# A change to a kernel

A Trainium2 kernel in raw Bass. Each change is traced through the code before it is run; then its result is given, and at the end why.

## The inputs

From the reference program:

~~~python
D_MODEL = 2048
BATCH = 1
SEQ = 1024
DEPTH = 1
MEM_LEN = 256
MIX_WIDTH = D_MODEL
A_WIDTH = MIX_WIDTH // 2
A_HEAD_DIM = 128
A_HEADS = A_WIDTH // A_HEAD_DIM
CONV_K = 5
CHUNK = 64
B_WIDTH = MIX_WIDTH // 4
B_HEAD_DIM = 64
B_Q_HEADS = B_WIDTH // B_HEAD_DIM
B_KV_HEADS = B_Q_HEADS // 4
WINDOW = 128
C_WIDTH = MIX_WIDTH // 4
C_HEADS = 4
C_HEAD_DIM = C_WIDTH // C_HEADS
ROPE_THETA = 10000.0
EPS = 1e-6
IN_SIZES = (A_WIDTH, A_WIDTH, A_WIDTH, A_WIDTH, A_HEADS, A_HEADS, A_HEADS, A_HEADS,
            B_WIDTH, B_KV_HEADS * B_HEAD_DIM, B_KV_HEADS * B_HEAD_DIM, B_WIDTH,
            C_WIDTH, C_WIDTH)
IN_WIDTH = sum(IN_SIZES)
kernel_name = "hybrid_deltanet_swa_sink_memxattn_layer"
F32 = jnp.float32
_drawn_inputs = setup_inputs
def setup_inputs(seed: int = 0) -> dict:
    key = jax.random.key(seed)
    ks = jax.random.split(key, 20)
    nrm = lambda k_, shape: jax.random.normal(k_, shape, F32)
    x = nrm(ks[0], (BATCH, SEQ, D_MODEL))
    mem = nrm(ks[1], (BATCH, MEM_LEN, D_MODEL))
    norm_w = 1.0 + 0.02 * nrm(ks[2], (DEPTH, D_MODEL))
    w_in = nrm(ks[3], (DEPTH, D_MODEL, IN_WIDTH)) * D_MODEL ** -0.5
    conv_w_a = nrm(ks[4], (DEPTH, CONV_K, 3 * A_WIDTH)) * CONV_K ** -0.5
    a_log_fwd = jnp.log(jax.random.uniform(ks[5], (DEPTH, A_HEADS), F32, 1.0, 16.0))
    a_log_bwd = jnp.log(jax.random.uniform(ks[6], (DEPTH, A_HEADS), F32, 1.0, 16.0))
    dt_f = jnp.exp(jax.random.uniform(ks[7], (DEPTH, A_HEADS), F32, jnp.log(1e-3), jnp.log(1e-1)))
    dt_b = jnp.exp(jax.random.uniform(ks[8], (DEPTH, A_HEADS), F32, jnp.log(1e-3), jnp.log(1e-1)))
    dt_bias_fwd = dt_f + jnp.log(-jnp.expm1(-dt_f))
    dt_bias_bwd = dt_b + jnp.log(-jnp.expm1(-dt_b))
    o_norm_a = 1.0 + 0.02 * nrm(ks[9], (DEPTH, A_HEAD_DIM))
    q_norm_b = 1.0 + 0.02 * nrm(ks[10], (DEPTH, B_HEAD_DIM))
    k_norm_b = 1.0 + 0.02 * nrm(ks[11], (DEPTH, B_HEAD_DIM))
    sink_b = 0.5 * nrm(ks[12], (DEPTH, B_Q_HEADS))
    mem_norm_w = 1.0 + 0.02 * nrm(ks[13], (DEPTH, D_MODEL))
    w_mem_kv = nrm(ks[14], (DEPTH, D_MODEL, 2 * C_WIDTH)) * D_MODEL ** -0.5
    q_norm_c = 1.0 + 0.02 * nrm(ks[15], (DEPTH, C_HEAD_DIM))
    k_norm_c = 1.0 + 0.02 * nrm(ks[16], (DEPTH, C_HEAD_DIM))
    w_out = nrm(ks[17], (DEPTH, MIX_WIDTH, D_MODEL)) * MIX_WIDTH ** -0.5
    return {"x": x, "mem": mem, "norm_w": norm_w, "w_in": w_in, "conv_w_a": conv_w_a,
            "a_log_fwd": a_log_fwd, "a_log_bwd": a_log_bwd, "dt_bias_fwd": dt_bias_fwd,
            "dt_bias_bwd": dt_bias_bwd, "o_norm_a": o_norm_a, "q_norm_b": q_norm_b,
            "k_norm_b": k_norm_b, "sink_b": sink_b, "mem_norm_w": mem_norm_w,
            "w_mem_kv": w_mem_kv, "q_norm_c": q_norm_c, "k_norm_c": k_norm_c, "w_out": w_out}
def setup_inputs(seed=0):
    import zlib
    import numpy as np
    out = dict(_drawn_inputs(seed))
    spreads = {}
    factors = {'norm_w': 4.548,
     'o_norm_a': 22.56,
     'q_norm_b': 22.415,
     'k_norm_b': 23.25,
     'sink_b': 8.0,
     'mem_norm_w': 8.0,
     'q_norm_c': 8.0,
     'k_norm_c': 8.0}
    for name, (base, spread) in spreads.items():
        noise = np.random.default_rng([zlib.crc32(name.encode()), seed]).standard_normal(out[name].shape)
        drawn = base * np.exp(spread * noise) if base else spread * noise
        out[name] = __import__('jax').numpy.asarray(drawn.astype(out[name].dtype))
    for name, factor in factors.items():
        out[name] = (out[name] * factor).astype(out[name].dtype)
    return out
~~~

## The kernel

This version passes the check below. Parts that the changes do not touch are left out, as marked.

~~~python
from contextlib import ExitStack
import numpy as np
import concourse.bass as bass
from concourse import mybir
ALU = mybir.AluOpType
ACT = mybir.ActivationFunctionType
AX_X = mybir.AxisListType.X
F32 = mybir.dt.float32
F32R = mybir.dt.float32r
P = 128
D_MODEL, SEQ, MEM_LEN = 2048, 1024, 256
KT = D_MODEL // P
HALF = 512
NH = SEQ // HALF
A_HEADS, CONV_K, PAD = 8, 5, 2
CHUNK = 128
NC = SEQ // CHUNK
# ... lines 18 to 28 left out
T_CQ = T_GATE + 1
TILES = T_CQ + 4
LEVELS = (2, 4, 8, 16, 32, 64)
class Names:
# ... lines 33 to 35 left out
    def sb(self, name, shape, dt=F32):
        return self.stack.enter_context(self.nc.sbuf_tensor(self.prefix + name, shape, dt))
    def ps(self, name, shape, dt=F32):
        return self.stack.enter_context(self.nc.psum_tensor(self.prefix + name, shape, dt))
    def sem(self, name):
        self.sems.append(self.nc.alloc_semaphore(name=self.prefix + name))
        return self.sems[-1]
# ... lines 43 to 46 left out
def front_stage(nc, c, args, x_hi, x_lo, proj, kv_scratch, gate_rows, cols, stored):
# ... lines 48 to 55 left out
    with ExitStack() as stack:
# ... lines 57 to 60 left out
        conv, res = n.sb("conv", [P, SEQ]), n.sb("res", [P, 2, SEQ])
# ... lines 62 to 81 left out
        s_kv, s_kst, s_ksq, s_ksum, s_kroot, s_kr, s_kn = (
            n.sem(x) for x in ("s_kv", "s_kst", "s_ksq", "s_ksum", "s_kroot", "s_kr", "s_kn"))
        s_acc, s_taken, s_tap, s_th, s_res = (n.sem(x) for x in ("s_acc", "s_taken", "s_tap", "s_th", "s_res"))
        s_st, s_left = n.sem("s_st"), n.sem("s_left")
        s_nst, g_in, g_x, g_a, g_reset, g_rows, g_st, g_tr, g_cols = (
            n.sem(x) for x in ("s_nst", "g_in", "g_x", "g_a", "g_reset", "g_rows", "g_st", "g_tr", "g_cols"))
# ... lines 88 to 107 left out
        def _(sp):
# ... lines 109 to 154 left out
            for b in range(2):
                sp.wait_ge(s_lo, STEPS * 4 + MEM_UNITS + b - 3)
                load(TILES - 1 + MEM_TILES, b)
# ... lines 158 to 163 stand in the diff
        @block.gpsimd
        def _(pool):
            pool.sem_inc(s_left, LEFT0)
            pool.dma_start(taps[:], args["conv_w"]).then_inc(s_taps, 16)
            for j in range(2):
                pool.memset(padded[:, j, 0:PAD], 0.0).then_inc(s_margin, 1)
                pool.memset(padded[:, j, PAD + SEQ:], 0.0).then_inc(s_margin, 1)
# ... lines 171 to 188 left out
            def store(i, first, pair, kinds, convs, ths):
                for j, kind in enumerate(kinds):
                    if kind in "pg":
                        pool.wait_ge(s_taken, first * 2 + (2 * j + 2))
# ... lines 193 to 199 stand in the diff
                    pool.wait_ge(s_st, first * 16 + 16 * (j + 1))
                    pool.sem_inc(s_left, 1)
                    if kind == "g":
                        resets()
            each_step(pool, store)
        @block.tensor
        def _(pe):
# ... lines 207 to 264 left out
            with pe.Fori(1, 12) as i:
                for j in range(4):
                    t = i * 4 + j
                    tile(i, j, t, lambda: pe.wait_ge(s_taken, t * 2 - 6))
            for j in range(3):
                t = 48 + j
                tile(48, j, t, lambda: pe.wait_ge(s_taken, t * 2 - 6))
# ... lines 272 to 281 left out
        def _(act):
# ... lines 283 to 335 left out
            def step(i, first, pair, kinds, convs, ths):
                for j, kind in enumerate(kinds):
# ... lines 338 to 348 left out
                    elif kind == "z":
                        act.wait_ge(s_taken, t * 2 + 2)
                        act.wait_ge(s_left, t + (LEFT0 - 1))
                        act.activation(res[:, parity], padded[:, parity, PAD:PAD + SEQ], ACT.Tanh,
                                       scale=0.5).then_inc(s_th, 1)
# ... lines 354 to 357 left out
        def _(dve):
# ... lines 359 to 437 left out
            def step(i, first, pair, kinds, convs, ths):
# ... lines 439 to 441 left out
                for j, kind in enumerate(kinds):
# ... lines 443 to 448 left out
                    for h in range(NH):
# ... lines 450 to 453 left out
                        dve.tensor_tensor(body[:, bass.ts(h, HALF)], acc[:, bank + h], rstd[:, bass.ts(h, HALF)],
                                          ALU.mult).then_inc(s_taken, 1)
                    if kind == "c":
                        done = (convs + kinds[:j].count("c")) * CONV_K
                        dve.wait_ge(s_taken, t * 2 + 2)
# ... lines 459 to 473 left out
                    elif kind != "p":
                        dve.wait_ge(s_th, ths + (j + 1 - kinds[:j].count("p")))
                        dve.wait_ge(s_taken, t * 2 + 2)
                        dve.scalar_tensor_tensor(res[:, parity], res[:, parity], 1.0, body, ALU.add,
                                                 ALU.mult).then_inc(s_res, 1)
            each_step(dve, step)
            for half in range(2):
                dve.wait_ge(g_tr, half + 1)
                for group in range(4):
                    src = acc[:, 6 + half].rearrange("p (n r) -> p r n", r=P)[:, 32 * group:32 * group + A_HEADS, :]
# ... lines 484 to 486 left out
def delta_stage(nc, c, proj, gate_rows, cols, args, mixed, stored, kv_scratch, early):
    NT = 2 * NC
    with ExitStack() as stack:
        n = Names(nc, stack, "dl_")
        qk, v, z = n.sb("qk", [P, 2, SEQ]), n.sb("v", [P, SEQ]), n.sb("z", [P, 2, SEQ])
        grow = n.sb("grow", [P, 2, SEQ])
        dec, root = n.sb("dec", [P, NT, P]), n.sb("root", [P, 2, SEQ])
        k_rows, v_rows = n.sb("k_rows", [P, NC, P]), n.sb("v_rows", [P, 2, NC, P])
        hc = n.sb("hc", [P, 4, NC])
        negc, egc, kdc = (n.sb(x, [P, 2, NC]) for x in ("negc", "egc", "kdc"))
        glast, cdec = n.sb("glast", [P, 2, NC]), n.sb("cdec", [P, 2, 2, NC])
        mt, wt = n.sb("mt", [P, NT, P]), n.sb("wt", [P, NT, P])
        d, zz = wt[:, 0:NC], wt[:, NC:NT]
# ... lines 500 to 506 stand in the diff
        l_qk, l_v, l_g, l_z, l_on, l_neg, l_mask = (n.sem(x) for x in ("l_qk", "l_v", "l_g", "l_z", "l_on", "l_neg", "l_mask"))
        e_sq, e_nm, e_rt, e_ex, e_hat = (n.sem(x) for x in ("e_sq", "e_nm", "e_rt", "e_ex", "e_hat"))
        e_hc, e_ec, e_gl, e_dif = (n.sem(x) for x in ("e_hc", "e_ec", "e_gl", "e_dif"))
        e_neg, e_dec, e_eg, e_qd = (n.sem(x) for x in ("e_neg", "e_dec", "e_eg", "e_qd"))
        e_tr, e_rows, e_scaled = (n.sem(x) for x in ("e_tr", "e_rows", "e_scaled"))
        e_qk, e_pt, e_g, e_mt, e_d1 = (n.sem(x) for x in ("e_qk", "e_pt", "e_g", "e_mt", "e_d1"))
        e_both = n.sem("e_both")
# ... lines 514 to 521 stand in the diff
        a_t = [n.sem(f"a_t{i}") for i in range(2)]
        a_sq, a_sum, a_ln, a_rq = (n.sem(x) for x in ("a_sq", "a_sum", "a_ln", "a_rq"))
        k_raw, k_two = v[:], k_rows[:].rearrange("p a n -> p (a n)")
        k_pad, rq = early["k_pad"], early["rq"]
# ... lines 526 to 531 left out
        def heads(slot):
            for h in range(A_HEADS):
                slot(h, h % 2, h < A_HEADS - 1, h > 0)
        def after_first(h):
            return h > 0
# ... lines 537 to 548 left out
        def _(sp):
            def tiles(h, j, k=1):
                return proj[bass.ds(h * 4 + j, k)].rearrange("a p n -> p a n")
            def load(h, parity, again):
# ... lines 553 to 561 left out
                sp.dma_start(v[:], proj[bass.ds(h * 4 + 2, 1)].rearrange("a p n -> p (a n)")).then_inc(l_v, 16)
            def load_z(h, parity, again):
                if again:
                    sp.wait_ge(l_z, h * 16)
                    sp.wait_ge(f_res, h - 1)
                sp.dma_start(z[:, parity], proj[bass.ds(h * 4 + 3, 1)].rearrange("a p n -> p (a n)")).then_inc(l_z, 16)
# ... lines 568 to 571 left out
            sp.dma_start(onorm[:], args["o_norm"]).then_inc(l_on, 16)
            def early_loads():
                for name in ("cos", "sin", "window", "qw", "kw", "cw", "sink", "rot", "half_ones", "pair_ones"):
                    sp.dma_start(early[name][:], args[name]).then_inc(a_c, 16)
                sp.dma_start(early["kvt"][:], kv_scratch).then_inc(a_c, 16)
                for part, tile in ((0, T_BQ), (4, T_CQ)):
                    sp.dma_start(early["q_in"][:, 0, part:part + 4],
                                 proj[tile:tile + 4, :, 0:P].rearrange("a p n -> p a n")).then_inc(a_c, 16)
            def early_tile(i):
                if i >= 2:
                    sp.wait_ge(a_sq, i - 1)
                sp.dma_start(qk[:, i % 2], proj[T_BQ + i if i < 4 else T_CQ + i - 4]).then_inc(a_t[i % 2], 16)
            def early_first():
                sp.wait_ge(e_tr, A_HEADS * 4)
                sp.dma_start(k_raw, proj[T_BK]).then_inc(a_k, 16)
                sp.wait_ge(e_g, A_HEADS * 4)
                sp.wait_ge(e_qd, A_HEADS * 4)
                early_tile(0)
                early_tile(1)
            def slot(h, parity, more, before):
                if more:
                    load(h + 1, 1 - parity, True)
                    load_z(h + 1, 1 - parity, before)
                else:
                    early_first()
                if before:
                    store(h - 1)
                if h == 1:
                    sp.wait_ge(stored, 16)
                    early_loads()
                if not more:
                    for i in range(2, 8):
                        early_tile(i)
            def store(h):
# ... lines 606 to 614 stand in the diff
                act.wait_ge(l_qk, g * 16 + 16)
                act.wait_ge(e_hat, g * 2 + E0)
                for j in (1, 0):
                    act.activation(root[:, j], qk[:, j], ACT.Square).then_inc(e_sq, 1)
            def roots(g, j):
                for half in range(2):
                    act.wait_ge(e_nm, g * 4 + (2 * (1 - j) + half + 1))
                    act.activation(root[:, j, bass.ts(half, HALF)], pp[:, half], ACT.Ln,
                                   bias=c["eps4"][:, 0:1]).then_inc(e_rt, 1)
                act.wait_ge(e_rt, g * 4 + (2 * (1 - j) + 2))
                act.activation(root[:, j], root[:, j], ACT.Exp, scale=-0.5).then_inc(e_ex, 1)
# ... lines 626 to 631 left out
            def decays(g, first, count):
                for tile in range(first, first + count):
# ... lines 634 to 636 left out
                    act.activation(dec[:, tile], dec[:, tile], ACT.Exp,
                                   bias=negc[:, direction, chunk:chunk + 1]).then_inc(e_dec, 1)
# ... lines 639 to 643 left out
            def key_rows(g):
                if after_first(g):
                    act.wait_ge(e_scaled, g * 4)
                for half in range(2):
                    act.wait_ge(e_tr, g * 4 + (half + 1))
                    act.activation(k_rows[:, 4 * half:4 * half + 4], pp[:, half].rearrange("p (a n) -> p a n", n=P),
                                   ACT.Copy).then_inc(e_rows, 1)
            def value_rows(g, parity):
                if after_first(g - 1):
                    act.wait_ge(s_o, g * NC - NC)
                for half in range(2):
                    act.wait_ge(e_tr, g * 4 + (half + 3))
                    act.activation(v_rows[:, parity, 4 * half:4 * half + 4],
                                   pp[:, half].rearrange("p (a n) -> p a n", n=P), ACT.Copy, scale=0.5).then_inc(e_rows, 1)
# ... lines 658 to 664 stand in the diff
                for half in range(2):
                    act.wait_ge(f_nm, f * 2 + (half + 1))
                    act.activation(osq[:, bass.ts(half, HALF)], pp[:, half], ACT.Ln, scale=1.0 / P,
# ... lines 668 to 673 stand in the diff
                    act.activation(as_blocks(d[:, 2 * b:2 * b + 2].rearrange("p a n -> p (a n)"), LEVELS[L - 1]),
                                   alternating(ring[:, b], 2 * P, 2 * P, LEVELS[L - 1]), ACT.Copy).then_inc(s_tl, 1)
            def take_w(h):
                for b in range(4):
                    act.wait_ge(s_w, h * 4 + (b + 1))
                    act.activation(wt[:, 4 * b:4 * b + 4], ring[:, b].rearrange("p (a n) -> p a n", n=P),
                                   ACT.Copy, scale=-1.0).then_inc(s_wd, 1)
            def early_square(i):
                act.wait_ge(a_t[i % 2], 16 * (i // 2 + 1))
# ... lines 683 to 695 stand in the diff
                                   bias=c["eps"][:, 0:1]).then_inc(a_kln, 1)
                act.wait_ge(a_kln, 2)
                act.activation(k_two, k_two, ACT.Exp, scale=-0.5).then_inc(a_kroot, 1)
                for i in range(2, 5):
                    early_square(i)
                act.wait_ge(a_unit, 1)
                act.wait_ge(a_c, 16 * 13)
                act.activation(k_two, k_raw, ACT.Copy, scale=early["kw"][:, 0:1]).then_inc(a_kn, 1)
                for i in range(5, 8):
                    early_square(i)
            def early_rotation():
                for half in range(2):
                    act.wait_ge(a_rot, half + 1)
                    act.activation(k_raw[:, bass.ts(half, HALF)], pp[:, 1], ACT.Copy).then_inc(a_turned, 1)
                act.wait_ge(a_sum, 8)
                sums = norms.rearrange("p (b t) -> p b t", t=12)
                act.activation(rq[:, :, 0:8], sums[:, :, 0:8], ACT.Ln, bias=c["eps64"][:, 0:1]).then_inc(a_ln, 1)
# ... lines 713 to 730 stand in the diff
                    row_exps(g)
                if more:
                    value_rows(g, q)
                    decays(g, 0, 5)
                if more:
                    decays(g, 5, 5)
                else:
                    early_norms()
                take_t(h)
                if more:
                    decays(g, 10, 6)
                take_w(h)
                if not more:
                    early_rotation()
            squares(0)
            for j in (1, 0):
                for half in range(2):
                    act.wait_ge(e_nm, 2 * (1 - j) + half + 1)
                    act.activation(root[:, j, bass.ts(half, HALF)], pp[:, half] if j else ring[:, half], ACT.Ln,
                                   bias=c["eps4"][:, 0:1]).then_inc(e_rt, 1)
            for j in (1, 0):
                act.wait_ge(e_rt, 2 * (1 - j) + 2)
                act.activation(root[:, j], root[:, j], ACT.Exp, scale=-0.5).then_inc(e_ex, 1)
# ... lines 754 to 756 left out
            for which, dst in enumerate((k_rows, v_rows[:, 0])):
                for half in range(2):
                    act.wait_ge(e_tr, 2 * which + half + 1)
                    act.activation(dst[:, 4 * half:4 * half + 4], po[:, half].rearrange("p (a n) -> p a n", n=P),
                                   ACT.Copy, scale=0.5 if which else 1.0).then_inc(e_rows, 1)
# ... lines 762 to 765 left out
        def _(pool):
            def neg_rows(g):
                pool.wait_ge(l_g, g * 16 + 16)
                if after_first(g):
                    pool.wait_ge(e_mt, g * 4 + M0)
                    pool.wait_ge(e_pt, g * 4)
                else:
                    pool.wait_ge(l_neg, 16)
                for direction in range(2):
                    pool.tensor_tensor(dec[:, direction * NC:(direction + 1) * NC],
                                       grow[:, direction].rearrange("p (a n) -> p a n", n=P),
                                       neg[:, direction, None, :].to_broadcast([P, NC, P]), ALU.add).then_inc(e_neg, 1)
            def decayed_queries(g, parity):
                pool.wait_ge(e_eg, g * 2 + 2)
                pool.wait_ge(e_hat, g * 2 + (E0 + 2))
                if after_first(g - 1):
                    pool.wait_ge(s_o, g * NC - NC)
                for direction in range(2):
                    pool.tensor_tensor(qd[:, parity, direction * NC:(direction + 1) * NC],
                                       qk[:, 0].rearrange("p (a n) -> p a n", n=P),
                                       grow[:, direction].rearrange("p (a n) -> p a n", n=P), ALU.mult).then_inc(e_qd, 2)
            def scaled_rows(g, parity):
                pool.wait_ge(e_rows, g * 4 + 2)
                pool.wait_ge(e_ec, g * 3 + 3)
                for dst, src, scale in ((kbe, k_rows, egc), (kd, k_rows, kdc)):
                    for direction in range(2):
                        pool.tensor_tensor(dst[:, parity, direction * NC:(direction + 1) * NC], src[:],
                                           scale[:, direction, :, None].to_broadcast([P, NC, P]),
                                           ALU.mult).then_inc(e_scaled, 1)
            def first_inverse(g, parity):
                halves = [slice(direction * NC, (direction + 1) * NC) for direction in range(2)]
                for direction, half in enumerate(halves):
                    pool.wait_ge(e_mt, g * 4 + (M0 + 2 * direction + 2))
                    pool.tensor_tensor(dt[:, parity, half], mt[:, half],
                                       one_level[:, direction, None, :].to_broadcast([P, NC, P]), ALU.mult).then_inc(e_d1, 1)
                pool.wait_ge(e_d1, g * 4 + 2)
                for half in halves:
# ... lines 803 to 818 stand in the diff
            pool.wait_ge(a_c, 16 * 13)
            pool.wait_ge(a_turned, 2)
            pool.tensor_tensor(k_raw, k_raw, early["sin"][:], ALU.mult).then_inc(a_prod, 1)
            pool.tensor_tensor(k_two, k_two, early["cos"][:], ALU.mult).then_inc(a_prod, 1)
            pool.wait_ge(a_prod, 2)
            pool.wait_ge(a_pad, 1)
            pool.tensor_tensor(k_pad[:, P:P + SEQ], k_raw, k_two, ALU.add).then_inc(a_pad, 1)
        @block.vector
        def _(dve):
            dve.sem_inc(e_hat, E0)
            dve.sem_inc(e_mt, M0)
            def columns(g):
                dve.wait_ge(l_g, g * 16 + 16)
                if after_first(g):
# ... lines 833 to 840 left out
                dve.tensor_tensor(negc[:], hc[:, 2:4], hc[:, 0:2], ALU.subtract).then_inc(e_dif, 1)
                dve.wait_ge(e_dif, g * 2 + 1)
                dve.tensor_tensor(kdc[:], glast[:], negc[:], ALU.add).then_inc(e_dif, 1)
# ... lines 844 to 865 left out
            def turn(h, parity, level, b):
                if level == 0:
                    dve.wait_ge(e_d1, h * 4 + 4)
                else:
                    dve.wait_ge(s_id, h * LZ + (4 * (level - 1) + b + 1))
                dve.transpose(d[:, 2 * b:2 * b + 2].rearrange("p a n -> p (a n)"),
                              rows_d(parity, 2 * b, 2, level)).then_inc(s_td, 1)
            def take_i(h, parity, level, b):
# ... lines 874 to 890 stand in the diff
                                ring[:, t % 2, 0:2 * P].rearrange("p (a n) -> p a n", n=P)).then_inc(s_vd, 1)
                if t == NC - 1:
                    return
# ... lines 894 to 906 left out
            def slot(h, parity, more, before):
                g, q = h + 1, 1 - parity
                for b in range(4):
                    turn(h, parity, 0, b)
                for level in range(L):
                    for b in range(4):
                        take_z(h, level, b)
                    if more and level == 0:
                        columns(g)
                    if more and level == 1:
                        unit(g, 1)
                    for b in range(4):
                        take_i(h, parity, level, b)
                        if b > 0 and level + 1 < L - 1:
                            turn(h, parity, level + 1, b - 1)
                    if level + 1 < L - 1:
# ... lines 923 to 930 stand in the diff
                    matrix(g, 1)
                for t in range(NC):
                    scan_step(h, parity, t)
                    if more and t == 1:
                        matrix(g, 2)
                        matrix(g, 3)
# ... lines 937 to 940 left out
                dve.tensor_tensor(pt[:, 0, tiles], pp[:, b % 2].rearrange("p (a n) -> p a n", n=P),
                                  dec[:, tiles], ALU.mult).then_inc(e_pt, 1)
# ... lines 943 to 948 stand in the diff
                dve.wait_ge(e_dec, 4 * b + 4)
                dve.scalar_tensor_tensor(mt[:, tiles], ring[:, 2 + b % 2].rearrange("p (a n) -> p a n", n=P), -1.0,
# ... lines 951 to 954 left out
            for direction in range(2):
                half = slice(direction * NC, (direction + 1) * NC)
                dve.wait_ge(e_mt, M0 + 2 * direction + 2)
                dve.tensor_tensor(dt[:, 0, half], mt[:, half],
                                  one_level[:, direction, None, :].to_broadcast([P, NC, P]), ALU.mult).then_inc(e_d1, 1)
            dve.tensor_tensor(mt[:, 0:NC], mt[:, 0:NC], mt[:, NC:NT], ALU.add).then_inc(e_both, 1)
            for direction in range(2):
                half = slice(direction * NC, (direction + 1) * NC)
                dve.wait_ge(e_d1, direction + 1)
                dve.tensor_tensor(dt[:, 0, half], dt[:, 0, half],
# ... lines 965 to 971 stand in the diff
                for half in range(2):
                    pe.wait_ge(e_sq, g * 2 + (1 - j + 1))
# ... lines 974 to 978 left out
                    pe.matmul(pp[:, half], c["ones"][:], root[:, j, bass.ts(half, HALF)],
                              start=True, stop=True).then_inc(e_nm, 1)
            def to_rows(g, which, before):
                if which == 0:
                    pe.wait_ge(e_hat, g * 2 + (E0 + 2))
                    if before is not None:
                        pe.wait_ge(f_rt, before * 2 + 2)
# ... lines 986 to 994 left out
            def queries_keys(g):
                for half in range(2):
                    pe.wait_ge(e_rows, g * 4 + (half + 3))
                    for i in range(4):
                        cols_ = bass.ts(4 * half + i, P)
# ... lines 1000 to 1002 left out
            def keys_keys(g):
                for half in range(2):
                    pe.wait_ge(e_pt, g * 4 + (2 * half + 2))
                    for i in range(4):
                        cols_ = bass.ts(4 * half + i, P)
# ... lines 1008 to 1010 left out
            def end_sums(f, bank_free, count):
                pe.wait_ge(bank_free, count)
                for half in range(2):
                    pe.wait_ge(f_sq, f * 2 + (half + 1))
                    pe.matmul(pp[:, half], c["ones"][:], osq[:, bass.ts(half, HALF)],
                              start=True, stop=True).then_inc(f_nm, 1)
# ... lines 1017 to 1089 left out
            def early_sums(i):
# ... lines 1091 to 1094 left out
                for b in range(NC):
                    cols_ = slice(12 * b + 2 * i, 12 * b + 2 * i + 2) if i < 4 else slice(12 * b + 4 + i, 12 * b + 5 + i)
# ... lines 1097 to 1115 left out
            def slot(h, parity, more, before):
                g, q = h + 1, 1 - parity
                for level in range(L):
                    for b in range(4):
                        products_z(h, level, b)
                    if not more and level >= 2:
                        early_sums(2 * level - 4)
                        if level == 2:
                            early_key_sums(0)
                    if more and level == 0:
                        norm_sums(g, 1)
                    if more and level == 2:
                        to_rows(g, 0, h - 1 if before else None)
                    if more and level == 4:
                        queries_keys(g)
                    if before and level == 1:
                        if more:
                            end_sums(h - 1, e_rt, g * 4 + 4)
                        else:
                            end_sums(h - 1, e_mt, A_HEADS * 4 + M0)
                    for b in range(4):
                        products_i(h, parity, level, b)
                    if more and level == 0:
                        norm_sums(g, 0)
                    if more and level == 2:
                        to_rows(g, 1, None)
                    if not more and level >= 2:
                        early_sums(2 * level - 3)
                        if level == 2:
                            early_key_sums(1)
                    if level == L - 2:
                        for b in range(4):
                            transposes(h, parity, b)
                for b in range(4):
                    products_w(h, parity, b)
                if more:
                    keys_keys(g)
                else:
                    early_rotate(0)
                for t in range(NC):
                    scan_step(h, parity, t)
                    if not more and t == 1:
                        early_rotate(1)
# ... lines 1159 to 1164 left out
            for half in range(2):
                for i in range(4):
                    cols_ = bass.ts(4 * half + i, P)
                    last = pe.matmul(ring[:, 2 + half, bass.ts(i, P)], qk[:, 1, cols_], qk[:, 1, cols_],
# ... lines 1169 to 1171 left out
            for half in range(2):
                pe.wait_ge(e_rt, half + 1)
                for i in range(4):
                    cols_ = bass.ts(4 * half + i, P)
                    last = pe.matmul(pp[:, half, bass.ts(i, P)], qk[:, 1, cols_], qk[:, 0, cols_],
# ... lines 1177 to 1179 left out
            for which, rows in enumerate((qk[:, 1], v[:])):
                for half in range(2):
                    if which:
                        pe.wait_ge(e_rows, half + 1)
                    for i in range(4):
                        last = pe.transpose(po[:, half, bass.ts(i, P)], rows[:, bass.ts(4 * half + i, P)], ident[:])
                    last.then_inc(e_tr, 1)
            heads(slot)
# ... lines 1188 to 1194 stand in the diff
    with ExitStack() as stack:
        n = Names(nc, stack, "at_")
        cos, sin, window, kvt, k_pad, rq, q_in, qw, cw_, rot = (
            early[x] for x in ("cos", "sin", "window", "kvt", "k_pad", "rq", "q_in", "qw", "cw", "rot"))
        rot_q, qcos, v_in, nsink = (n.sb("rot_q", [P, P]), n.sb("qcos", [P, SEQ]), n.sb("v_in", [P, SEQ]),
                                    n.sb("nsink", [P, 2, 4]))
        v_rows = n.sb("v_rows", [P, BLK + 2, P])
        mem_v = n.sb("mem_v", [P, 2, HALF])
# ... lines 1203 to 1206 left out
        prob = n.sb("prob", [P, 2, SEQ])
# ... lines 1208 to 1210 left out
        ps = n.ps("ps", [P, 2, 2, HALF])
        tp, po, px = n.ps("tp", [P, 2, HALF]), n.ps("po", [P, HALF]), n.ps("px", [P, HALF])
        l_v, l_q, l_z = (n.sem(x) for x in ("l_v", "l_q", "l_z"))
        p_zero, p_w = n.sem("p_zero"), n.sem("p_w")
        k_v, k_vd, k_mt, k_mk = (n.sem(x) for x in ("k_v", "k_vd", "k_mt", "k_mk"))
        b_rot, b_q, b_mem = (n.sem(x) for x in ("b_rot", "b_q", "b_mem"))
        b_s, b_a, b_m, b_n, b_e, b_es, b_d, b_p = (
            n.sem(x) for x in ("b_s", "b_a", "b_m", "b_n", "b_e", "b_es", "b_d", "b_p"))
        b_t, b_td, b_o, b_res = (n.sem(x) for x in ("b_t", "b_td", "b_o", "b_res"))
        st_b, st_c = n.sem("st_b"), n.sem("st_c")
# ... lines 1221 to 1231 left out
        def _(sp):
            sp.dma_start(v_in[:], proj[T_BV]).then_inc(l_v, 16)
            def load(h, parity):
                if after(h, 1):
                    sp.wait_ge(l_z, h * 32)
# ... lines 1237 to 1246 left out
                sp.dma_start(z_in[:, parity, 0:4], proj_block(T_BZ, h)).then_inc(l_z, 16)
                sp.dma_start(z_in[:, parity, 4:8], proj_block(T_CZ, h)).then_inc(l_z, 16)
            load(0, 0)
            def store(h):
                sp.wait_ge(b_res, h * 2 + 1)
                sp.dma_start(mixed[A_HEADS:A_HEADS + 4, :, bass.ds(h * P, P)].rearrange("a p n -> p a n"),
                             out_b[:]).then_inc(st_b, 16)
                sp.wait_ge(b_res, h * 2 + 2)
                sp.dma_start(mixed[A_HEADS + 4:A_HEADS + 8, :, bass.ds(h * P, P)].rearrange("a p n -> p a n"),
                             out_c[:]).then_inc(st_c, 16)
            def slot(h, parity, more, w):
                if more:
                    load(h + 1, 1 - parity)
                if h > 0:
# ... lines 1261 to 1266 stand in the diff
        def _(pool):
            pool.memset(v_rows[:, 0], 0.0).then_inc(p_zero, 1)
            pool.memset(v_rows[:, BLK + 1], 0.0).then_inc(p_zero, 1)
        @block.scalar
        def _(act):
            for m in range(2):
                act.wait_ge(k_mt, m + 1)
                act.activation(mem_v[:, m], ps[:, 1, m], ACT.Copy).then_inc(k_mk, 1)
            for half in range(2):
                act.wait_ge(k_v, half + 1)
                act.activation(v_rows[:, 1 + 4 * half:5 + 4 * half], tp[:, half].rearrange("p (a n) -> p a n", n=P),
                               ACT.Copy).then_inc(k_vd, 1)
# ... lines 1279 to 1295 left out
            def take_t(h, u):
# ... lines 1297 to 1300 left out
                for i in range(2):
                    act.wait_ge(b_t, h * 10 + (2 * u + i + 1))
                    if u < LAST:
                        act.activation(pt_b[:, h % 2, :, i, u], tp[:, i, 0:W].rearrange("p (a n) -> p a n", n=P),
                                       ACT.Copy).then_inc(b_td, 1)
                    else:
                        act.activation(pt_c[:, i], tp[:, i].rearrange("p (a n) -> p a n", n=P),
                                       ACT.Copy).then_inc(b_td, 1)
            def slot(h, parity, more, w):
                for u in range(U):
                    if u < LAST:
                        exps(h, u + 1, (parity + u + 1) % 2, parity)
                    elif more:
                        exps(h + 1, 0, (parity + U) % 2, 1 - parity)
                    take_t(h, u)
# ... lines 1316 to 1318 left out
        def _(dve):
            dve.tensor_scalar(rot_q[:], rot[:], qw[:, 0:1], None, ALU.mult).then_inc(p_w, 1)
            dve.tensor_scalar(qcos[:], cos[:], qw[:, 0:1], None, ALU.mult).then_inc(p_w, 1)
            dve.tensor_scalar(nsink[:], early["sink"][:], -1.0, None, ALU.mult).then_inc(p_w, 1)
            dve.wait_ge(p_w, 3)
            def queries(h, parity):
# ... lines 1325 to 1334 left out
                dve.tensor_tensor(q_tmp[:], px[:].rearrange("p (a n) -> p a n", n=P),
                                  sin[:, None, at].to_broadcast([P, 4, P]), ALU.mult).then_inc(b_q, 1)
# ... lines 1337 to 1387 left out
            def slot(h, parity, more, w):
                for u in range(U):
                    if u < LAST:
                        maxima(h, u + 1, (parity + u + 1) % 2, w)
                    elif more:
                        maxima(h + 1, 0, (parity + U) % 2, NEXT_WINDOW(h))
                    probabilities(h, u, (parity + u) % 2)
                    if h > 0 and u == 1:
                        results(h - 1, 1 - parity, 0)
                    if more and u == 1:
                        queries(h + 1, 1 - parity)
                    if h > 0 and u == 3:
                        results(h - 1, 1 - parity, 1)
# ... lines 1401 to 1408 left out
        def _(pe):
# ... lines 1410 to 1481 left out
            def slot(h, parity, more, w):
                for u in range(U):
                    if u + AHEAD < U:
                        scores(h, u + AHEAD, (parity + u) % 2, parity)
                    elif more:
                        scores(h + 1, u + AHEAD - U, (parity + u) % 2, 1 - parity)
                    transposes(h, u, (parity + u) % 2)
                    if h > 0 and u == 0:
                        window_values(h - 1)
                    if more and u == 1:
                        rotate(h + 1, 1 - parity)
                    if h > 0 and u == 2:
                        memory_values(h - 1)
# ... lines 1495 to 1506 left out
def output_stage(nc, c, mixed, w_out, x, out):
    FT, QUART = D_MODEL // P, 4
    NQ, NS, GROUP = FT // QUART, D_MODEL // HALF, 4
    with ExitStack() as stack:
# ... lines 1511 to 1514 left out
        res, x_in = n.sb("res", [P, GROUP, HALF]), n.sb("x_in", [P, GROUP, HALF])
# ... lines 1516 to 1649 left out
def program(nc, args, out):
    proj = nc.dram_tensor("proj_scratch", (TILES, P, SEQ), F32, kind=args.get("kind", "Internal")).ap()
    kv_scratch = nc.dram_tensor("kv_scratch", (P, 8, MEM_LEN), F32, kind="Internal").ap()
    gate_rows = nc.dram_tensor("gate_rows", (2, A_HEADS, SEQ), F32, kind="Internal").ap()
    mixed = nc.dram_tensor("mixed_scratch", (D_MODEL // P, P, SEQ), F32, kind=args.get("kind", "Internal")).ap()
    with ExitStack() as stack:
        n = Names(nc, stack, "c_")
        c = {"ones": n.sb("ones", [P, P])}
        values = {"one": 1.0, "eps": EPS, "eps4": 4 * EPS, "eps64": 64 * EPS, "eps128": 128 * EPS}
# ... lines 1659 to 1667 left out
        cols = n.sb("cols", [P, 4, A_HEADS, NC])
        c["ident"] = n.sb("ident", [P, P])
        stored = n.sem("stored")
        with ExitStack() as held:
            x_hi = held.enter_context(nc.sbuf_tensor("x_hi", [P, KT, SEQ], F32R))
            x_lo = held.enter_context(nc.sbuf_tensor("x_lo", [P, KT, SEQ], F32R))
            front_stage(nc, c, args, x_hi, x_lo, proj, kv_scratch, gate_rows, cols, stored)
        shapes = {"neg": [P, 2, P], "level1": [P, 2, P], "masks": [P, len(LEVELS), P]}
        for name in shapes:
            c[name] = n.sb(name, shapes[name])
# ... lines 1678 to 1688 stand in the diff
    row, col = np.meshgrid(np.arange(P), np.arange(P), indexing="ij")
    f = np.float32
# ... lines 1691 to 1701 left out
    half = B_DIM // 2
# ... lines 1703 to 1709 left out
    angle = inv[np.arange(P) % half][:, None] * np.arange(SEQ, dtype=f)[None, :]
# ... lines 1711 to 1758 left out
def kernel(**inputs):
# ... lines 1760 to 1763 left out
    args = {k: nc.dram_tensor("in_" + k, a.shape, mybir.dt.from_np(a.dtype), kind="ExternalInput").ap()
# ... lines 1765 to 1769 left out
~~~

## The check

Each version is built for the chip and then run in the instruction-level simulator with its race detector on. The run must end, and the outputs must be finite and agree with the reference within bounds. A version can fail by a data race, a semaphore race, a deadlock, NaN or inf, wrong values, a read of memory that it has not written, or a refusal by the build. The simulator fills memory that was never written with NaN and refuses most reads of bytes that still belong to an earlier tile. The race detector takes semaphore waits and drains, with what follows from them, as order. Queue order serves between TensorE's matmuls and transposes, except in the row-tile case below; on another engine it does not order a compute instruction's write after an earlier compute instruction's read, whatever the distance. It also counts as data races, when nothing orders them, two engines on one PSUM bank and 32-partition quadrant, reads included; two matmuls from different row tiles of one tiling mode into one bank and quadrant; and two Pool instructions in which different Q7 cores both read or both write the same 16 partitions, the cores being counted from each operand's start partition. A wait on an engine's compute instruction covers its earlier compute instructions. Most reads of SBUF or PSUM bytes last written under another tensor's name are refused, padding included.

## Change 1, to the kernel above

~~~diff
--- before.py
+++ after.py
@@ -158,6 +158,8 @@
             sp.wait_ge(g_rows, 2)
             for group in range(2):
                 sp.dma_start(gate_rows[group], gate_sums[32 * group:32 * group + A_HEADS, :]).then_inc(g_st, 16)
+            sp.wait_ge(s_taken, TILES * 2)
+            sp.dma_start(proj[TILES - 1], res[:, 0]).then_inc(stored, 16)
             sp.wait_ge(g_st, 32)
             sp.wait_ge(s_kst, 64)
             sp.wait_ge(s_nst, 16)
@@ -193,7 +195,6 @@
                     else:
                         pool.wait_ge(s_res, ths + (j + 1 - kinds[:j].count("p") + RES0))
                     if isinstance(first, int) and first + j == TILES - 1:
-                        pool.dma_start(proj[first + j], res[:, j % 2]).then_inc(stored, 16)
                         return
                     pool.dma_start(proj[bass.ds(first + j, 1)].rearrange("a p n -> p (a n)"),
                                    gate_raw if kind == "g" else res[:, j % 2]).then_inc(s_st, 16)
@@ -500,7 +501,7 @@
         dt, pt = n.sb("dt", [P, 2, NT, P]), n.sb("pt", [P, 2, NT, P])
         kd, kbe, qd = (n.sb(x, [P, 2, NT, P]) for x in ("kd", "kbe", "qd"))
         vnew, state = n.sb("vnew", [P, 2, 2, P]), n.sb("state", [P, 2, 2, P])
-        osq, fin = n.sb("osq", [P, SEQ]), n.sb("fin", [P, SEQ])
+        osq, fin = n.sb("osq", [P, SEQ]), early["fin"]
         onorm = n.sb("onorm", [P, 1])
         ring, pp, po = n.ps("ring", [P, 4, HALF]), n.ps("pp", [P, 2, HALF]), n.ps("po", [P, 2, HALF])
         masks, neg, one_level, ident = c["masks"], c["neg"], c["level1"], c["ident"]
@@ -514,8 +515,8 @@
         s_t, s_tl, s_td, s_z, s_zd, s_i, s_id = (n.sem(x) for x in ("s_t", "s_tl", "s_td", "s_z", "s_zd", "s_i", "s_id"))
         s_w, s_wd, s_vn, s_vd, s_s, s_sd, s_o = (
             n.sem(x) for x in ("s_w", "s_wd", "s_vn", "s_vd", "s_s", "s_sd", "s_o"))
-        f_sq, f_nm, f_rt, f_rc, f_x, f_res, f_st = (
-            n.sem(x) for x in ("f_sq", "f_nm", "f_rt", "f_rc", "f_x", "f_res", "f_st"))
+        f_sq, f_nm, f_rt, f_rc, f_x, f_n, f_half, f_res, f_st = (
+            n.sem(x) for x in ("f_sq", "f_nm", "f_rt", "f_rc", "f_x", "f_n", "f_half", "f_res", "f_st"))
         a_c, a_k, a_ksq, a_ksum, a_kln, a_kroot, a_unit, a_kn, a_turned, a_rot, a_pad, a_prod = (
             n.sem(x) for x in ("a_c", "a_k", "a_ksq", "a_ksum", "a_kln", "a_kroot", "a_unit", "a_kn", "a_turned",
                                "a_rot", "a_pad", "a_prod"))
@@ -606,9 +607,10 @@
                 sp.wait_ge(f_res, h + 1)
                 sp.dma_start(mixed[bass.ds(h, 1)].rearrange("a p n -> p (a n)"), fin[:]).then_inc(f_st, 16)
             heads(slot)
-            store(A_HEADS - 1)
             sp.wait_ge(a_c, 16 * 13)
-            sp.wait_ge(f_st, 16 * A_HEADS)
+            sp.wait_ge(f_st, 16 * A_HEADS - 16)
+            sp.wait_ge(f_res, A_HEADS)
+            sp.dma_start(mixed[A_HEADS - 1], fin[:]).then_inc(stored, 16)
         @block.scalar
         def _(act):
             def squares(g):
@@ -658,7 +660,7 @@
             def end_squares(f):
                 act.wait_ge(s_o, f * NC + NC)
                 if after_first(f):
-                    act.wait_ge(f_x, f * 2)
+                    act.wait_ge(f_n, f)
                 for half in range(2):
                     act.activation(osq[:, bass.ts(half, HALF)], po[:, half], ACT.Square).then_inc(f_sq, 1)
             def end_roots(f):
@@ -668,6 +670,13 @@
                                    bias=c["eps"][:, 0:1]).then_inc(f_rt, 1)
                 act.wait_ge(f_rt, f * 2 + 2)
                 act.activation(osq[:], osq[:], ACT.Exp, scale=-0.5).then_inc(f_rc, 1)
+            def end_take(f):
+                act.wait_ge(f_half, 1)
+                if after_first(f):
+                    act.wait_ge(f_st, f * 16)
+                for half in range(2):
+                    act.activation(fin[:, bass.ts(half, HALF)], po[:, half], ACT.Copy,
+                                   scale=onorm[:, 0:1]).then_inc(f_x, 1)
             def take_t(h):
                 for b in range(4):
                     act.wait_ge(s_t, h * 4 + (b + 1))
@@ -683,13 +692,14 @@
                 if i >= 2:
                     act.wait_ge(a_sum, i - 1)
                 act.activation(root[:, i % 2], qk[:, i % 2], ACT.Square).then_inc(a_sq, 1)
-            def early_norms():
+            def early_squares():
                 act.wait_ge(a_k, 16)
                 act.wait_ge(e_scaled, A_HEADS * 4)
                 act.activation(k_two, k_raw, ACT.Square).then_inc(a_ksq, 1)
                 act.wait_ge(e_hat, 2 * A_HEADS + E0)
                 early_square(0)
                 early_square(1)
+            def early_norms():
                 for half in range(2):
                     act.wait_ge(a_ksum, half + 1)
                     act.activation(k_two[:, bass.ts(half, HALF)], pp[:, 1], ACT.Ln, scale=1.0 / B_DIM,
@@ -713,18 +723,22 @@
                 act.activation(rq[:, :, 8:12], sums[:, :, 8:12], ACT.Ln, bias=c["eps128"][:, 0:1]).then_inc(a_ln, 1)
                 act.wait_ge(a_ln, 2)
                 act.activation(rq[:], rq[:], ACT.Exp, scale=-0.5).then_inc(a_rq, 1)
+                act.activation(negc[:, 0, 0:1], c["one"][:, 0:1], ACT.Ln)
             def slot(h, parity, more, before):
                 g, q = h + 1, 1 - parity
                 if more:
                     squares(g)
                 if before:
                     end_squares(h - 1)
+                if not more:
+                    early_squares()
                 if more:
                     roots(g, 1)
                 if more:
                     roots(g, 0)
                 if before:
                     end_roots(h - 1)
+                    end_take(h - 1)
                 if more:
                     key_rows(g)
                     column_exps(g, q)
@@ -803,16 +817,28 @@
                     pool.tensor_tensor(dt[:, parity, half], dt[:, parity, half],
                                        ident[:, None, :].to_broadcast([P, NC, P]), ALU.add).then_inc(e_d1, 1)
                 pool.tensor_tensor(mt[:, 0:NC], mt[:, 0:NC], mt[:, NC:NT], ALU.add).then_inc(e_both, 1)
-            def prepare(g, parity):
-                neg_rows(g)
-                decayed_queries(g, parity)
-                scaled_rows(g, parity)
-                first_inverse(g, parity)
             neg_rows(0)
             pool.wait_ge(stored, 16)
+            pool.wait_ge(e_d1, 4)
             decayed_queries(0, 0)
             scaled_rows(0, 0)
-            heads(lambda h, parity, more, before: prepare(h + 1, 1 - parity) if more else None)
+            def end(f, parity):
+                pool.wait_ge(f_rc, f + 1)
+                pool.wait_ge(f_x, f * 2 + 2)
+                pool.tensor_tensor(fin[:], fin[:], osq[:], ALU.mult).then_inc(f_n, 1)
+                pool.wait_ge(f_n, f + 1)
+                pool.wait_ge(l_z, f * 16 + 16)
+                pool.tensor_tensor(fin[:], fin[:], z[:, parity], ALU.mult).then_inc(f_res, 1)
+            def slot(h, parity, more, before):
+                if more:
+                    neg_rows(h + 1)
+                if before:
+                    end(h - 1, 1 - parity)
+                if more:
+                    decayed_queries(h + 1, 1 - parity)
+                    scaled_rows(h + 1, 1 - parity)
+                    first_inverse(h + 1, 1 - parity)
+            heads(slot)
             pool.memset(k_pad[:], 0.0).then_inc(a_pad, 1)
             pool.wait_ge(a_kroot, 1)
             pool.tensor_tensor(k_raw, k_raw, k_two, ALU.mult).then_inc(a_unit, 1)
@@ -874,17 +900,6 @@
                 dve.wait_ge(s_i, h * LZ + (4 * level + b + 1))
                 left = left_d(parity, 2 * b, 2, level)
                 dve.tensor_tensor(left, as_blocks(ring[:, b, 0:2 * P], LEVELS[level]), left, ALU.add).then_inc(s_id, 1)
-            def end(f, parity):
-                dve.wait_ge(l_on, 16)
-                if after_first(f):
-                    dve.wait_ge(f_st, f * 16)
-                dve.wait_ge(f_rc, f + 1)
-                for half in range(2):
-                    dve.scalar_tensor_tensor(fin[:, bass.ts(half, HALF)], po[:, half], onorm[:, 0:1],
-                                             osq[:, bass.ts(half, HALF)], ALU.mult, ALU.mult).then_inc(f_x, 1)
-                dve.wait_ge(f_x, f * 2 + 2)
-                dve.wait_ge(l_z, f * 16 + 16)
-                dve.scalar_tensor_tensor(fin[:], fin[:], 0.5, z[:, parity], ALU.mult, ALU.mult).then_inc(f_res, 1)
             def scan_step(h, parity, t):
                 dve.wait_ge(s_vn, h * NC + (t + 1))
                 dve.tensor_copy(vnew[:, t % 2],
@@ -923,8 +938,6 @@
                         turn(h, parity, level + 1, 3)
                     if more and level == 1:
                         unit(g, 0)
-                    if before and level == 2:
-                        end(h - 1, q)
                 if more:
                     attention(g, q)
                     matrix(g, 0)
@@ -943,6 +956,8 @@
             columns(0)
             unit(0, 1)
             unit(0, 0)
+            dve.wait_ge(l_on, 16)
+            dve.tensor_scalar(onorm[:], onorm[:], 0.5, None, ALU.mult).then_inc(f_half, 1)
             for b in range(4):
                 tiles = slice(4 * b, 4 * b + 4)
                 dve.wait_ge(e_g, 2 * (b % 2) + 2)
@@ -965,7 +980,18 @@
                                   ident[:, None, :].to_broadcast([P, NC, P]), ALU.add).then_inc(e_d1, 1)
             first_attention(3)
             heads(slot)
-            end(A_HEADS - 1, 1)
+            f, parity = A_HEADS - 1, (A_HEADS - 1) % 2
+            dve.wait_ge(f_half, 1)
+            dve.wait_ge(l_z, f * 16 + 16)
+            dve.wait_ge(f_st, f * 16)
+            dve.wait_ge(s_o, f * NC + NC)
+            for half in range(2):
+                cols_ = bass.ts(half, HALF)
+                dve.scalar_tensor_tensor(fin[:, cols_], po[:, half], onorm[:, 0:1], z[:, parity, cols_],
+                                         ALU.mult, ALU.mult).then_inc(f_x, 1)
+            dve.wait_ge(f_x, f * 2 + 2)
+            dve.wait_ge(f_rc, f + 1)
+            dve.scalar_tensor_tensor(fin[:], fin[:], 1.0, osq[:], ALU.mult, ALU.mult).then_inc(f_res, 1)
         @block.tensor
         def _(pe):
             def norm_sums(g, j):
@@ -1188,7 +1214,7 @@
             pe.wait_ge(a_ln, 2)
             pe.wait_ge(a_turned, 2)
             end_sums(A_HEADS - 1, f_rt, 2 * (A_HEADS - 1))
-def attention_stage(nc, c, proj, early, mixed):
+def attention_stage(nc, c, proj, early, mixed, stored):
     BLK, W = SEQ // P, 3 * P
     U = 5
     LAST = U - 1
@@ -1261,6 +1287,7 @@
                     store(h - 1)
             blocks(slot)
             store(BLK - 1)
+            sp.wait_ge(stored, 32)
             sp.wait_ge(st_b, 16 * BLK)
             sp.wait_ge(st_c, 16 * BLK)
         @block.gpsimd
@@ -1678,11 +1705,11 @@
         BLK = SEQ // P
         held = ExitStack()
         early = {name: held.enter_context(nc.sbuf_tensor("e_" + name, shape, F32)) for name, shape in (
-            ("k_pad", [P, SEQ + 2 * P]), ("rq", [P, BLK, 12]), ("cos", [P, SEQ]), ("sin", [P, SEQ]),
+            ("fin", [P, SEQ]), ("k_pad", [P, SEQ + 2 * P]), ("rq", [P, BLK, 12]), ("cos", [P, SEQ]), ("sin", [P, SEQ]),
             ("window", [P, 3, 3 * P]), ("kvt", [P, 8, MEM_LEN]), ("q_in", [P, 2, 8, P]), ("qw", [P, 1]), ("kw", [P, 1]),
             ("cw", [P, 1]), ("sink", [P, 2, 4]), ("rot", [P, P]), ("half_ones", [P, 2]), ("pair_ones", [P, P]))}
         delta_stage(nc, c, proj, gate_rows, cols, args, mixed, stored, kv_scratch, early)
-        attention_stage(nc, c, proj, early, mixed)
+        attention_stage(nc, c, proj, early, mixed, stored)
         held.close()
         output_stage(nc, c, mixed, args["w_out"], args["x"], out)
 def shape_constants():
~~~

### Trace

**Step 1. The hunks in order.**
- Front SP: waits `s_taken` at `TILES * 2`, then stores `res[:, 0]` to `proj[TILES - 1]`, `stored` +16. Front Pool: the same store is removed.
- `fin` becomes `early["fin"]`, 4096 bytes per partition. New semaphores `f_n` and `f_half`.
- Delta SP: the last `fin` store increments `stored`, with `f_st` waited only to 112.
- ACT: `end_squares` waits `f_n`; new `end_take` copies `po` into `fin`; `early_squares` is split out and moved ahead of `end_roots`; an `Ln` goes to `negc[:, 0, 0:1]`.
- Pool: waits `e_d1` at 4; new `end` and a new slot order.
- DVE: `end` is removed from the slot; `onorm` is halved; a written-out ending for head 7 reads `po`, `z` and `osq`.
- Attention: SP waits `stored` at 32. `early` gains `fin`.

**Step 2. The moved front store.** The constants printed give `TILES = T_CQ + 4`, and PE's last tiles are `t = 48 + j` for j in 0..2, so `TILES` is 51. The last tile is t = 50, j = 0 in Pool's `store`, so `res[:, j % 2]` was `res[:, 0]`: the same buffer. Tiles 47 to 50 are the four C query tiles, and the store branch for plain kinds waited on `s_taken` at 50*2 + 2 = 102, which equals `TILES * 2`. SP's new wait is 102 as well. SP has already issued `load(TILES - 1 + MEM_TILES, b)`, so no load of tile 50 is held behind this wait.

**Step 3. Can delta overwrite `res` while the store is in flight?** `fin` now sits ahead of `qk`, so every delta tensor up to `osq` moves by 4096 bytes. The exact address of `res` depends on left-out lines. `pool.wait_ge(stored, 16)` still precedes writes to `kd`, `kbe` and `qd`. Of the tensors after them, `vnew`, `state` and `osq` are written from the scan onward. If the shift puts `pt[:, 1]` there, its first write is `attention(1)`. That follows `queries_keys(1)`, which waits on `e_rows`; ACT's `key_rows(1)` before it waits `e_scaled` at 4, which Pool supplies after `stored`. No printed write slips ahead.

**Step 4. `stored` at 16 and 32.** The second increment is issued by SP after `f_res` reaches 8. SP itself waited for 16 in slot 1, and Pool's chain to head 6 also lies behind its own wait. The values 16 and 32 therefore come from one DMA each. `early["fin"]` stays allocated until `held.close()`, and attention's SP waits for 32 first.

**Step 5. ACT, Pool and SP for middle heads.** Take slot 1, f = 0. ACT squares `po` (`f_sq` 2), reaches `f_rc` 1, then `end_take(0)` waits `f_half` 1 and raises `f_x` to 2. Pool waits `f_rc` 1 and `f_x` 2, multiplies, sets `f_n` 1, waits for it, and waits `l_z` 16; `f_res` becomes 1. SP then stores and gives `f_st` 16.
Take slot 4, f = 3. `end_squares` needs `f_n` 3, so `osq` is free. `end_take` needs `f_st` 48, so `fin` is free.
Slot 7, f = 6, gives `f_res` 7 and `f_st` 112, which matches the `16 * A_HEADS - 16` wait. Is there a cycle with `load_z`? In slot h it waits `f_res` at h, which comes from `end(h-1)`; of SP's work that needs `store(h-2)`, already issued in slot h-1, and loads issued ahead of this wait. No cycle.

**Step 6. Pool's `e_d1` wait.** DVE raises `e_d1` to 4 from `e_mt` and its own products. These need `neg_rows(0)`, which Pool issued earlier, and do not visibly need `e_qd` or `e_scaled`. No printed cycle is formed.

**Step 7. `early_squares` before `end_roots(6)`.** Its waits, `a_k` 16, `e_scaled` 32 and `e_hat`, are fed by work for head 7 done in slot 6. However, `a_ksq` used to follow ACT's reads of `pp` in `end_roots(6)` and now precedes them. PE's key sums go to `pp[:, 1]`, since `early_norms` reads that bank. Whether `early_key_sums` has another wait on `f_rt` stands in left-out lines, so this place stays open.

**Step 8. `negc` and `onorm`.** ACT's write to `negc` follows its reads in `decays(7)`: those raise `e_dec`, which DVE's matrices consume on the way to the transposes that `take_t(7)` waits for. `onorm` is halved after `l_on` 16, and `end_take` waits `f_half`. The factor one half for `z` moves correctly into `onorm`.

**Step 9. The last head on DVE.** The removed `end` waited `f_rc` at f + 1 before it read `po`. The new order is `f_half` 1, `l_z` 128, `f_st` 112, `s_o` 64, then two `scalar_tensor_tensor` instructions reading `po[:, 0]` and `po[:, 1]`. Only afterwards comes `dve.wait_ge(f_rc, f + 1)`.
Who else reads `po` for head 7? PE ends with `end_sums(A_HEADS - 1, ...)`, whose `f_sq` waits are 15 and 16. Those increments come from `end_squares(7)`: ACT waits `s_o` 64 and `f_n` 7, then runs `Square` on `po[:, 0]` and `po[:, 1]`. The call stands in a left-out line, but `f_sq` 16 and `f_rc` 8 cannot otherwise be reached.

**Step 10. Does anything order those two readers?** `s_o` 64 orders both after PE's writes and releases both together. `f_n` 7 and `f_st` 112 concern head 6 only. DVE does not wait on `f_sq` 15 or 16 before its reads. ACT does not wait on `f_x` 15 or 16: `end_squares` lost its `f_x` wait, and an older unseen wait for 16 there would have deadlocked the passing kernel, where `f_x` came after `f_rc`.
The Trainium skill's page on PSUM says that ScalarE and VectorE collide on one bank and quadrant even when both only read. Both instructions span all 128 partitions of the same two banks. Disjoint banks at one moment would be timing, not order.

**Step 11. What follows.** Arithmetically the ending is right: `fin` is `po` times half `onorm` times `z`, then times `osq`, and the second multiply waits `f_x` 16 and `f_rc` 8. So the fault is the unordered pair of PSUM reads, not a value. Middle heads avoid it because ACT performs both reads of `po`.

**Step 12. Weighing.** The ACT and DVE reads of `po` for head 7 are unordered on every schedule. The `pp` question of step 7 is only possible, and would be of the same class. No hang, refusal or unwritten read precedes them in the printed lines. The forecast is a data race: a PSUM bank conflict on `po` at the end of the delta stage.

Verdict before the run: it fails with a data race (chance of passing: 6 in 100).

### Result

The version failed with a data race.

~~~text
PsumBankConflict: PSUM bank conflict (core 0): Activation READ(dl_po) and the earlier DVE READ(dl_po) both use PSUM bank 6, partitions 0-31, and nothing orders them: the earlier instruction is DVE instruction #1317 and engine Activation is only synchronized with DVE instructions through #1316.
Prior Instruction I-6062 : DVE TensorScalarPtr wait:S[dl_s_o]>=64 out=[dt.float32@e_fin_set:[[1024, 128], [1, 512]]] in=[dt.float32@dl_po_set:[[1024, 128], [1, 512]], dt.float32@dl_onorm_set:[[1, 128], [1, 1]], dt.float32@dl_z_set+1024:[[2048, 128], [1, 512]]] op0=AluOpType.mult reverse0=False op1=AluOpType.mult reverse1=False apply_transpose=False is_tensor_scalar_addr=False is_scalar_tensor_tensor=True is_tensor_tensor_scan=False negate_second_output=False  update:S[dl_f_x]++1
Current Instruction I-4090 : ACT Activation wait:S[dl_f_n]>=7 out=[dt.float32@dl_osq_set:[[1024, 128], [1, 512]]] in=[dt.float32@dl_po_set:[[1024, 128], [1, 512]], 0, 1, 0] func=ActivationFunctionType.Square  update:S[dl_f_sq]++1
~~~

## Trying a fix

Steps 9 and 10 found this fault: Prior I-6062 is DVE's head 7 read of `po`, released by `dl_s_o` 64; Current I-4090 is ACT's `Square`, waiting `dl_f_n` 7, covered only through DVE #1316 of #1317. A repair must order these reads.

~~~diff
--- before.py
+++ after.py
@@ -986,4 +986,5 @@
             dve.wait_ge(f_st, f * 16)
             dve.wait_ge(s_o, f * NC + NC)
+            dve.wait_ge(f_sq, f * 2 + 2)
             for half in range(2):
                 cols_ = bass.ts(half, HALF)
~~~

`f_sq` reaches 16 only when both of ACT's head 7 squares have finished, so DVE's reads of `po` follow them. ACT needs just `s_o` 64 and `f_n` 7 from Pool's head 6, neither behind DVE's ending, so no cycle forms. The later multiply already waits `f_x` 16 and `f_rc` 8. A fault hidden in the last store or attention, or the open `pp` question, remains possible but less likely. Chance of passing: 87 in 100.

The patched version passed the check.

The run confirms the cause: with DVE held until `f_sq` 16, the conflict on `po` is gone and no other fault shows, though the patched version was not run on a chip. The patch cures the fault. It gives up the overlap of DVE's first `po` reads with ACT's two squares for head 7, and makes the kept `s_o` wait redundant, since `f_sq` already carries that order. The hunks were tested only together. The try's word "just" left out ACT's queue: the call of `end_squares(7)` stands in left-out lines after `early_rotation`, whose waits for `a_rot` and `a_sum` have producers that are partly left out. That none of these lies behind DVE's ending rests on the pass.

## Why change 1 failed

The deciding rule is that two engines may not touch one PSUM bank and quadrant when nothing orders the two accesses, reads included. The check states it, and the Trainium skill's PSUM page reports such ScalarE and VectorE reads, where they overlap, on trn2 ending in error 1004 and wrong data. Before the change, `end` waited `f_rc` before reading `po`, so both squares had finished. A chip would meet the collision whenever the two reads of one bank overlap; the failing version was not run there.

The trace in hindsight. The forecast was right, and steps 9 and 10 decided it. The call of `end_squares(7)` stood in a left-out line and was inferred from `f_sq` 16; the ACT instruction in the message confirms it. One phrase of step 10 is loose: each of these instructions reads one bank, as the message shows, and it takes the two instructions of each engine to cover both banks. The second doubt, `pp` in step 7, rested on the left-out waits of `early_key_sums`; the patched version keeps the `early_squares` move and passes, so the simulator finds no conflict there. Step 7's account of the waits was also incomplete: `early_square` waits on `a_t` as well, and the loads that raise `a_k` and `a_t` are issued by SP in slot 7, after work for head 7 from slot 6. Steps 3 and 6 also leaned on unseen lines, and the pass clears them for the simulator.

To carry over. When a change moves a wait below PSUM reads to start them earlier, list every other engine that reads or writes the same bank and quadrant, and check that something, such as a semaphore, orders the two accesses, in either direction; a shared wait on the producer orders neither reader against the other.
